# Feed-forward blocks, a gated convolution mixer and two conditioned attention layers

A Trainium2 kernel in raw Bass, and a series of changes to it. Each change is traced through the code, then its result is given.

Each engine has an `Eng` list that is replayed on its own queue; a marked operation other than a DMA adds 1 to that engine's semaphore, and later operations wait on marks that were traced before them. Weight chunks arrive by DMA in `raw` and are split into a high part `w1` and a remainder `w2`, so that a product is formed by three matmuls. Banks 0 to 3 of `ps` are handed out in turn by `take()`, banks 4 to 7 serve scores, small sums, the norm broadcast and the column sums, and `free[b]` holds the mark of a bank's last reader. `ada_sums` queues 24 small matmuls over `acc`, which `fill` issues in gaps of the TensorE work and `ada_bias` reads from bank 5. Tensors of one phase, such as those opened on `ax`, take SBUF bytes that an earlier phase released.

## The inputs

The reference program's inputs, by name, type and shape:

~~~text
x: float32 [1, 256, 1024]
meta_tokens: float32 [16, 1024]
norm_gains: float32 [1, 6, 1024]
ffn_w_in: float32 [1, 2, 1024, 5632]
ffn_w_out: float32 [1, 2, 2816, 1024]
a_w_in: float32 [1, 1024, 3088]
a_conv_w: float32 [1, 4, 1024]
a_conv_b: float32 [1, 1024]
a_gate_b: float32 [1, 16]
a_w_out: float32 [1, 1024, 1024]
b_w_in: float32 [0, 1024, 4096]
b_f_bias: float32 [0, 1024]
b_lb_raw: float32 [1, 1024]
b_g_norm: float32 [0, 1024]
b_w_out: float32 [0, 1024, 1024]
c_2: float32 [1, 1024]
w_ada_2: float32 [2, 1024, 3072]
b_ada_2: float32 [2, 3072]
pre_norm_g_2: float32 [2, 1024]
w_in_2: float32 [2, 1024, 4096]
conv_w_2: float32 [2, 3, 512]
rel_bias_2: float32 [32, 8]
w_out_2: float32 [2, 1024, 1024]
post_norm_g_2: float32 [2, 1024]
~~~

## The kernel

This version passes the check below. Parts that the changes do not touch are left out, as marked.

~~~python
from contextlib import ExitStack
from functools import partial
import numpy as np
import concourse.bass as bass
from concourse import mybir
F32 = mybir.dt.float32
F32R = mybir.dt.float32r
ALU = mybir.AluOpType
ACT = mybir.ActivationFunctionType
AX_X = mybir.AxisListType.X
P = 128
D = 1024
KT = D // P
S = 256
NMETA = 16
T = S + NMETA
DFF = 2816
NF = DFF // P
NH = 8
EPS = 1e-6
NEG = -1.0e30
CH = 1024
NB_FFN = 2 * NF + NF
NB_A = 25 + 8
NB_L = 40
NCHUNK = 2 * NB_FFN + NB_A + 2 * NB_L
NADA = 48
V_NG = 0
V_CW = V_NG + 48
V_CB = V_CW + 32
V_BADA = V_CB + 8
V_PRE = V_BADA + 48
V_POST = V_PRE + 16
V_CW2 = V_POST + 16
V_C = V_CW2 + 24
V_GB = V_C + 8
NVEC = V_GB + 2
C_ID = 0
C_ONE = C_ID + 128
C_MASK = C_ONE + 128
C_EH = C_MASK + 272
C_SEL = C_EH + 64
NCONST = C_SEL + 1024
def bucket_of(rel):
    n = np.abs(rel)
    nf = np.maximum(n, 1).astype(np.float32)
    large = 8 + (np.log(nf / np.float32(8)) / np.float32(np.log(1024 / 8)) * np.float32(8)).astype(np.int32)
    large = np.minimum(large, 15)
    return np.where(rel > 0, 16, 0) + np.where(n < 8, n, large)
# ... lines 50 to 66 left out
class Eng:
    def __init__(self, sem):
        self.sem, self.n, self.ops, self.seen = sem, 0, [], {}
    def wait(self, *marks):
        for m in marks:
            if m is not None and self.seen.get(id(m[0]), 0) < m[1]:
                self.seen[id(m[0])] = m[1]
                self.ops.append((None, m))
    def __call__(self, fn, *after):
        self.wait(*after)
        self.n += 1
        self.ops.append((fn, (self.sem, 1)))
        return (self.sem, self.n)
    def quiet(self, fn, *after):
        self.wait(*after)
        self.ops.append((fn, None))
    def dma(self, fn, mark, *after):
        self.wait(*after)
        self.ops.append((fn, (mark[0], 16)))
        return mark
    def replay(self, eng):
        for fn, m in self.ops:
            if fn is None:
                eng.wait_ge(m[0], m[1])
            elif m is None:
                fn()
            else:
                fn().then_inc(m[0], m[1])
def build(nc, xT, wst, wada, vec, cst, tab, rb, outT):
    ctx = ExitStack()
    with ctx:
        def sb(name, shape, dt=F32, c=ctx):
            return c.enter_context(nc.sbuf_tensor(name, shape, dt))
        def sem(name):
            return ctx.enter_context(nc.semaphore(name))
        NRAW, NW, NADR = 5, 5, 3
        raw = sb("raw", [P, NRAW, CH])
        w1 = sb("w1", [P, NW, CH], F32R)
        w2 = sb("w2", [P, NW, CH], F32R)
        hT = sb("hT", [P, KT, T])
        u1 = sb("u1", [P, KT, T], F32R)
        u2 = sb("u2", [P, KT, T], F32R)
        yg = sb("yg", [P, KT, T])
        sq = sb("sq", [P, 4, T])
        sqa = sb("sqa", [P, T])
        tmp = sb("tmp", [P, 4, T])
        vc = sb("vc", [P, NVEC])
        cs = sb("cs", [P, NCONST])
        gh = sb("gh", [P, 24])
        cact = sb("cact", [P, KT])
        mod = sb("mod", [P, 48])
        G2 = sb("G2", [P, 2, KT])
        GP2 = sb("GP2", [P, 2, KT])
        sst = sb("sst", [P, 4])
        rst = sb("rst", [P, 4])
        eps3 = sb("eps3", [P, 4])
        diag = sb("diag", [P, T])
        Bt = sb("Bt", [P, NH, 384])
        ps = ctx.enter_context(nc.psum_tensor("ps", [P, 8, 512], F32))
        se = {k: sem("s_" + k) for k in ("pe", "act", "dve", "pool")}
        pe, act, dve, pool = (Eng(se[k]) for k in ("pe", "act", "dve", "pool"))
        sp = Eng(None)
        s_raw = [sem(f"s_raw{i}") for i in range(NRAW)]
        s_ada = [sem(f"s_ada{i}") for i in range(NADR)]
        s_in = [sem(f"s_in{i}") for i in range(6)]
        s_x = [sem(f"s_x{i}") for i in range(4)]
        s_out, s_msk = sem("s_out"), sem("s_msk")
        ident = cs[:, C_ID:C_ID + 128]
        ones = cs[:, C_ONE:C_ONE + 128]
        drt = nc.dram_tensor("bias_rows", [NH, 129 * 513], F32)
        m_vec = sp.dma(partial(nc.sync.dma_start, vc[:, :], vec), (s_in[2], 16))
        m_x = []
        for q in range(4):
            m_x += 2 * [sp.dma(partial(nc.sync.dma_start, hT[:, 2 * q:2 * q + 2, :], xT[:, 2 * q:2 * q + 2, :]),
                               (s_x[q], 16))]
        m_cst = sp.dma(partial(nc.sync.dma_start, cs[:, 0:C_MASK], cst[:, 0:C_MASK]), (s_in[0], 16))
        st = {"load": 0, "split": 0, "use": 0}
        used, split, freed = {}, {}, {}
        landed = {}
        def load():
            c = st["load"]
            st["load"] += 1
            m = (s_raw[c % NRAW], 16 * (c // NRAW + 1))
            landed[c] = sp.dma(partial(nc.sync.dma_start, raw[:, c % NRAW, :], wst[c]), m, freed.get(c - NRAW))
        def advance(upto):
            while st["split"] <= min(upto, NCHUNK - 1):
                c = st["split"]
                st["split"] += 1
                while st["load"] < min(c + NRAW, NCHUNK):
                    load()
                r, a, b = raw[:, c % NRAW, :], w1[:, c % NW, :], w2[:, c % NW, :]
                m = act(partial(nc.scalar.copy, a, r), landed[c], used.get(c - NW))
                split[c] = freed[c] = dve(partial(nc.vector.tensor_tensor, b, r, a.bitcast(F32), ALU.subtract),
                                          m, landed[c], used.get(c - NW))
        def chunk(ahead=True):
            c = st["use"]
            st["use"] += 1
            if ahead:
                advance(c + NW - 1)
            pe.wait(split[c])
            return c
        def done_chunk(c, mark):
            used[c] = mark
        free = {b: None for b in range(8)}
        rot = [0]
        def take():
            b = rot[0] % 4
            rot[0] += 1
            return b
        def tile_products(out, c, kt, x1, x2, first, last, mark):
            o = (kt % 8) * P
            a, b = w1[:, c % NW, o:o + P], w2[:, c % NW, o:o + P]
            pe.quiet(partial(nc.tensor.matmul, out, a, x1, start=first, stop=False))
            pe.quiet(partial(nc.tensor.matmul, out, a, x2, start=False, stop=False))
            f = partial(nc.tensor.matmul, out, b, x1, start=False, stop=last)
            return pe(f) if mark else pe.quiet(f)
        HB = 3
        ready = []
        def head(x1, x2, n, high, low, order=range(KT), hook=None, nb=HB):
# ... lines 186 to 190 left out
            for i, kt in enumerate(order):
                if hook:
                    hook(i)
                o = kt * P
                pe.wait(high[kt])
                for b, c in zip(b_, c_):
                    for w in (w1, w2):
                        pe.quiet(partial(nc.tensor.matmul, ps[:, b, 0:n], w[:, c % NW, o:o + P], x1[:, kt, :],
                                         start=i == 0 and w is w1, stop=False))
                pe.wait(low[kt])
                for b, c in zip(b_, c_):
                    f = partial(nc.tensor.matmul, ps[:, b, 0:n], w1[:, c % NW, o:o + P], x2[:, kt, :], start=False,
# ... lines 203 to 209 left out
        def block(x1, x2, n, mid=None):
            if ready:
                return ready.pop(0)
            b = take()
            c = chunk()
            pe.wait(free[b])
            for kt in range(KT):
                if mid and kt == KT - 2:
                    mid()
                m = tile_products(ps[:, b, 0:n], c, kt, x1[:, kt, :], x2[:, kt, :], kt == 0, kt == KT - 1,
                                  kt == KT - 1)
            done_chunk(c, m)
            return b, m
        def row_of_tiles(n_out, n_k, x1, x2, n, evac, after):
            t = 0
            c = None
            if n_k == KT:
                head(x1, x2, n, *after)
                for j in range(n_out):
                    evac(j, *block(x1, x2, n, partial(early_sums, n) if j == n_out - 1 else None))
                return
            for j in range(n_out):
                b = take()
                pe.wait(free[b])
                for kt in range(n_k):
                    if j == n_out - 1 and kt == n_k // 2:
                        early_sums(n)
                    pe.wait(after[kt] if j == 0 else None)
                    if t % 8 == 0:
                        c = chunk()
                    end = t % 8 == 7 or kt == n_k - 1
                    m = tile_products(ps[:, b, 0:n], c, t, x1[:, kt, :], x2[:, kt, :], kt == 0, kt == n_k - 1, end)
                    if t % 8 == 7:
                        done_chunk(c, m)
                    t += 1
                evac(j, b, m)
# ... lines 246 to 248 left out
        def ada_load():
            k = ad["load"]
            ad["load"] += 1
            adr = sb_adr[k // 24]
            ada_land[k] = sp.dma(partial(nc.sync.dma_start, adr[:, k % NADR, :], wada[k]),
                                 (s_ada[k % NADR], 16 * (k // NADR + 1)), ada_used.get(k - NADR))
        def ada_step(acc, guard=None):
            k = ad["use"]
            ad["use"] += 1
            kt, third = (k % 24) // 3, k % 3
            a, w, c = acc[:, 1024 * third:1024 * third + 1024], sb_adr[k // 24][:, k % NADR, :], cact[:, kt:kt + 1]
            if kt == 0:
                m = dve(partial(nc.vector.tensor_scalar, a, w, c, None, ALU.mult), ada_land[k], m_cact, guard)
            else:
                m = dve(partial(nc.vector.scalar_tensor_tensor, a, w, c, a, ALU.mult, ALU.add), ada_land[k],
                        acc_m[third])
            ada_used[k] = acc_m[third] = m
            if ad["load"] % 24:
                ada_load()
        def ada_sums(l, acc):
            b = 5
            for n in range(24):
                ad_q.append((l, n, b, partial(nc.tensor.matmul, ps[:, b, n:n + 1], acc[:, 128 * n:128 * n + 128],
                                              ones[:, 0:1], start=True, stop=True)))
        def warm(count):
            pe.wait(free[4], m_cst)
            for _ in range(count):
                pe.quiet(partial(nc.tensor.matmul, ps[:, 4, 0:128], ones, ones, start=True, stop=True))
        def fill(count):
            for _ in range(min(count, len(ad_q))):
                l, n, b, f = ad_q.pop(0)
                if n == 0:
                    pe.wait(free[b], *acc_m.values())
                if n < 23:
                    pe.quiet(f)
                else:
                    ad["done"] = (l, b, pe(f))
        def ada_bias():
            if "done" in ad:
                l, b, m = ad.pop("done")
                free[b] = mod_m[l] = dve(partial(nc.vector.tensor_tensor, mod[:, 24 * l:24 * l + 24], ps[:, b, 0:24],
                                                 vc[:, V_BADA + 24 * l:V_BADA + 24 * l + 24], ALU.add), m, m_vec)
        ad_q = []
        mod_m = {}
        sqr = [None] * 4
        state = {"rms": None, "sqi": 0}
        def tok_tiles(n):
            return [(0, 128), (128, 256)] + ([(256, 272)] if n == T else [])
        def column_sums(src, n, first, last, *after):
            pe.wait(*after, free[7] if first else None)
            tt = tok_tiles(n)
            for j, (a, e) in enumerate(tt):
                f = partial(nc.tensor.matmul, ps[0:e - a, 7, j:j + 1], src[:, a:e], ones[:, 0:1],
                            start=(first and j == 0), stop=last, skip_group_check=True)
                m = pe(f) if j == len(tt) - 1 else pe.quiet(f)
            state["sum"] = m
            return m
        def square_beside(src, n, k, after):
            i = state["sqi"] % 4
            state["sqi"] += 1
            if k == 0:
                state["sqa"] = act(partial(nc.scalar.activation, sqa[:, 0:n], src, ACT.Square), after,
                                   state.get("sqa_read"))
                return
            q = act(partial(nc.scalar.activation, sq[:, i, 0:n], src, ACT.Square), after, sqr[i])
            if k < KT - 1:
                sqr[i] = state["sqa"] = pool(partial(nc.gpsimd.tensor_tensor, sqa[:, 0:n], sqa[:, 0:n],
                                                     sq[:, i, 0:n], ALU.add), q, state["sqa"])
            else:
                if ad_q:
                    fill(1)
                else:
                    warm(2)
                sqr[i] = column_sums(sq[:, i, :], n, False, True, q)
        def early_sums(n):
            state["sqa_read"] = column_sums(sqa, n, True, False, state["sqa"])
        def rms_broadcast(n):
            tt = tok_tiles(n)
            nt = len(tt)
            m = dve(partial(nc.vector.tensor_scalar, sst[:, 0:2], ps[:, 7, 0:2], 1.0 / D, EPS, ALU.mult, ALU.add),
                    state["sum"], state.get("pow"))
            if nt == 3:
                m = dve(partial(nc.vector.tensor_scalar, sst[0:16, 2:3], ps[0:16, 7, 2:3], 1.0 / D, EPS, ALU.mult,
                                ALU.add))
            free[7] = m
            m = state["pow"] = pool(partial(nc.gpsimd.tensor_tensor, rst[:, 0:nt], sst[:, 0:nt], eps3[:, 0:nt],
                                            ALU.pow), m, m_eps, state.get("diag"))
            if ad_q:
                fill(3)
            else:
                warm(5)
            for j, (a, e) in enumerate(tt):
                q = dve(partial(nc.vector.tensor_scalar, diag[0:e - a, a:e], cs[0:e - a, C_ID:C_ID + e - a],
                                rst[0:e - a, j:j + 1], None, ALU.mult), m, state.get("bc"))
                mm = pe(partial(nc.tensor.matmul, ps[:, 6, a:e], cs[0:e - a, C_ONE:C_ONE + 128],
                                diag[0:e - a, a:e], start=True, stop=True), q, free[6])
            ada_bias()
            state["diag"] = q
            state["bc"] = mm
            return mm
        tmpr = [None] * 4
        ustate = {"use": None}
        um, um1 = {}, {}
        def normalise(n, off, gain, shift, r_mark, h_marks, extra=None):
            out = []
            for k in range(KT):
                i = k % 4
                m = dve(partial(nc.vector.scalar_tensor_tensor,
                    tmp[:, i, 0:n], hT[:, k, off:off + n], gain(k), ps[:, 6, 0:n], ALU.mult, ALU.mult),
                    r_mark, h_marks[k], tmpr[i], extra)
                last = m
                if shift is None:
                    a = act(partial(nc.scalar.copy, u1[:, k, 0:n], tmp[:, i, 0:n]), m, ustate["use"])
                    out.append((k, i, a, None))
                else:
                    a = act(partial(nc.scalar.activation, u1[:, k, 0:n], tmp[:, i, 0:n], ACT.Identity,
                                                                  bias=shift(k)), m, ustate["use"])
                    out.append((k, i, a, shift(k)))
                um1[k] = a
                if k >= 1:
                    low(out, n)
            free[6] = last
            low(out, n)
            return None
        def low(out, n):
            k, i, a, s = out.pop(0)
            if s is None:
                m = dve(partial(nc.vector.tensor_tensor, u2[:, k, 0:n], tmp[:, i, 0:n],
                                                        u1[:, k, 0:n].bitcast(F32), ALU.subtract), a)
            else:
                m = dve(partial(nc.vector.scalar_tensor_tensor, u2[:, k, 0:n], tmp[:, i, 0:n], s,
                                                               u1[:, k, 0:n].bitcast(F32), ALU.add,
                                                               ALU.subtract), a)
            tmpr[i] = m
            um[k] = m
        def sums_of(n, off, h_marks):
            q, sl = {}, {}
            for k in range(KT):
                if k:
                    i = sl[k] = state["sqi"] % 4
                    state["sqi"] += 1
                    q[k] = act(partial(nc.scalar.activation, sq[:, i, 0:n], hT[:, k, off:off + n], ACT.Square),
                               h_marks[k], sqr[i])
                    if k < 5:
                        sqr[i] = acc = pool(partial(nc.gpsimd.tensor_tensor, sqa[:, 0:n], sqa[:, 0:n],
                                                    sq[:, i, 0:n], ALU.add), q[k], acc)
                else:
                    acc = act(partial(nc.scalar.activation, sqa[:, 0:n], hT[:, 0, off:off + n], ACT.Square),
                              h_marks[0], state.get("sqa_read"))
            a, b, c = sl[5], sl[6], sl[7]
            m = dve(partial(nc.vector.tensor_tensor, sq[:, b, 0:n], sq[:, a, 0:n], sq[:, b, 0:n], ALU.add), q[5],
                    q[6])
            m = sqr[a] = sqr[b] = dve(partial(nc.vector.tensor_tensor, sq[:, c, 0:n], sq[:, b, 0:n], sq[:, c, 0:n],
                                              ALU.add), q[7], m)
            state["sqa_read"] = column_sums(sqa, n, True, False, acc)
            sqr[c] = column_sums(sq[:, c, :], n, False, True, m)
            return rms_broadcast(n)
# ... lines 406 to 440 left out
        def ffn(n, gh_of, guard, hm, off):
# ... lines 442 to 459 left out
            def finish():
                j, m = pend.pop(0)
                i = j % 2
                a = act(partial(nc.scalar.copy, h1[:, j, :], hf[:, i, :]), m)
                hmk[j] = hfr[i] = dve(partial(nc.vector.tensor_tensor, h2[:, j, :], hf[:, i, :],
                                                                 h1[:, j, :].bitcast(F32), ALU.subtract), a)
            head(x1, x2, n, um1, um, nb=2 if n == T else HB)
            for j in range(NF):
                i = j % 2
# ... lines 469 to 471 left out
                    br_m.update(zip("rw", bias_rows()))
                bg, mg = block(x1, x2, n)
                s = free[bg] = act(partial(nc.scalar.activation, si[:, i, :], ps[:, bg, 0:n], ACT.Silu), mg, hfr[i])
                bu, mu = block(x1, x2, n)
                m = free[bu] = dve(partial(nc.vector.tensor_tensor, hf[:, i, :], si[:, i, :], ps[:, bu, 0:n],
                                                                   ALU.mult), s, mu, hfr[i])
                pend.append((j, m))
                if len(pend) > 1:
                    finish()
            ustate["use"] = mu
            finish()
            act.wait(br_m["r"])
            def evac(j, b, mk):
                square_beside(ps[:, b, 0:n], n, j, mk)
                if j < 3:
                    ada_step(acc)
                if j == 5:
                    ada_sums(0 if n == T else 1, acc)
                    fill(5)
                free[b] = ygm[j] = act(partial(nc.scalar.mul, yg[:, j, 0:n], ps[:, b, 0:n], gh_of(j)), mk, m_gh)
            ygm = {}
            row_of_tiles(KT, NF, h1, h2, n, evac, hmk)
            return add_back(n, off, ygm, hm)
        def add_back(n, off, ygm, hm, sums=False, last=False):
            r = rms_broadcast(n)
            fill(12)
            res, mul = {}, {}
            def add(k):
                eng, e = (pool, nc.gpsimd) if (sums or last) and k in (1, 3, 5) else (dve, nc.vector)
                res[k] = eng(partial(e.tensor_tensor, hT[:, k, off:off + n], hT[:, k, off:off + n],
                                     yg[:, k, 0:n], ALU.add), mul[k], hm[k])
                if sums:
                    i = state["sqi"] % 4
                    state["sqi"] += 1
                    q = act(partial(nc.scalar.activation, sq[:, i, 0:n], hT[:, k, off:off + n], ACT.Square),
                            res[k], sqr[i])
                    if k == 0:
                        warm(6)
                    sqr[i] = column_sums(sq[:, i, :], n, k == 0, k == KT - 1, q)
            for k in range(KT):
# ... lines 512 to 518 left out
        def vg(i):
            return lambda k: vc[:, V_NG + 8 * i + k:V_NG + 8 * i + k + 1]
        hm = m_x
        r = sums_of(T, 0, hm)
        advance(1)
        dve.wait(m_vec)
        normalise(T, 0, vg(0), None, r, hm)
        hm = ffn(T, lambda j: gh[:, j:j + 1], None, hm, 0)
        r = sums_of(T, 0, hm)
        normalise(T, 0, vg(2), None, r, hm)
        ax = ExitStack()
        zp = sb("zp", [P, 2, T + 3], F32, ax)
        cv = sb("cv", [P, 2, T], F32, ax)
        qk = sb("qk", [P, 8, T], F32, ax)
        vT = sb("vT", [P, 2, T], F32, ax)
        Vs = sb("Vs", [P, 3, NH, P], F32, ax)
        Wt = sb("Wt", [P, 2, 416], F32, ax)
        SW = sb("SW", [P, 2, 416], F32, ax)
        og = sb("og", [P, NH, S], F32, ax)
        y1 = sb("y1", [P, NH, S], F32R, ax)
        y2 = sb("y2", [P, NH, S], F32R, ax)
        g8 = sb("g8", [8, 6, T], F32, ax)
        rows = sb("rows", [8, 5, S], F32, ax)
# ... lines 542 to 546 left out
        act.wait(pe_done)
        dve.wait(pe_done)
        x1, x2 = u1[:, :, :], u2[:, :, :]
        mz = dve(partial(nc.vector.memset, zp[:, :, 0:3], 0.0))
        act.wait((dve.sem, dve.n))
        head(x1, x2, T, um1, um)
        b, m = block(x1, x2, T)
        gi, fx_, t1, t2, Fc, on = (g8[:, i, :] for i in range(6))
        m_gi = dve(partial(nc.vector.tensor_scalar, gi, ps[0:8, b, 0:T], vc[0:8, V_GB:V_GB + 1], None, ALU.add), m)
        m_f0 = free[b] = dve(partial(nc.vector.tensor_copy, fx_, ps[32:40, b, 0:T]), m)
        cw = lambda tap, j: vc[:, V_CW + 8 * tap + j:V_CW + 8 * tap + j + 1]
        zr = [None, None]
        cvr = [None, None]
        qkm = {}
        vr = [None, None]
        Vm = {}
        def v_transpose(h, mv):
            i = h % 2
            bt = take() if h == NH - 1 else 4 + i
            pe.wait(mv, free[bt])
            for j, (a, e) in enumerate(tok_tiles(T)):
                f = (partial(nc.tensor.transpose, ps[0:e - a, bt, 128 * j:128 * j + 128],
                                                               vT[:, i, a:e], ident))
                m = pe(f) if j == 2 else pe.quiet(f)
            vr[i] = m
            dve(partial(nc.vector.tensor_copy, Vs[:, 0:2, h, :],
                                              ps[:, bt, 0:256].rearrange("p (j v) -> p j v", v=128)), m)
            free[bt] = Vm[h] = dve(partial(nc.vector.tensor_copy, Vs[0:16, 2, h, :], ps[0:16, bt, 256:384]))
        gm = {}
        def log_gates(stage):
            if stage == 0:
                m = dve(partial(nc.vector.tensor_scalar, fx_, fx_, vc[0:8, V_GB + 1:V_GB + 2], None, ALU.add), m_f0)
                gm["ab"] = act(partial(nc.scalar.activation, t1, fx_, ACT.Abs), m)
            elif stage == 1:
                m = act(partial(nc.scalar.activation, t2, t1, ACT.Exp, scale=-1.0), gm["ab"])
                gm["l"] = act(partial(nc.scalar.activation, t1, t2, ACT.Ln, bias=cs[0:8, C_ONE:C_ONE + 1]), m)
            elif stage == 2:
                m = dve(partial(nc.vector.scalar_tensor_tensor, t2, fx_, 0.0, t1, ALU.min, ALU.subtract), gm["l"])
# ... lines 585 to 587 left out
                gm["M"] = dve(partial(nc.vector.tensor_tensor_scan, t2, on, t1, 0.0, ALU.mult, ALU.max), m)
            else:
                gm["nM"] = dve(partial(nc.vector.tensor_scalar, rows[:, 0, :], t2[:, 16:T], -1.0, None, ALU.mult),
                               gm["M"])
                gm["m"] = dve(partial(nc.vector.tensor_tensor, rows[:, 1, :], Fc[:, 16:T], t2[:, 16:T], ALU.add),
                              gm["M"])
        pend_s, pend_v = [], []
        for j in range(8):
            i = j % 2
# ... lines 597 to 603 left out
            b, m = block(x1, x2, T)
            if pend_v:
                v_transpose(*pend_v.pop())
            mv = free[b] = act(partial(nc.scalar.copy, vT[:, i, :], ps[:, b, 0:T]), m, vr[i])
            if 2 <= j < 6:
# ... lines 609 to 615 left out
        def gate_block(h):
            b, m = block(x1[:, :, 16:T], x2[:, :, 16:T], S)
            ogm[h] = free[b] = act(partial(nc.scalar.activation, og[:, h, :], ps[:, b, 0:S], ACT.Tanh, scale=0.5), m)
# ... lines 619 to 627 left out
        COL = [(0, 0, 256, 128), (256, 112, 256, 128), (400, 240, 256, 16)]
# ... lines 629 to 631 left out
        dve.wait(m_msk)
        def weights(h, b0=4, b1=5):
            i = h % 2
            mb = pe(partial(nc.tensor.matmul, ps[:, b0, 0:S], cs[0:8, C_SEL + 128 * h:C_SEL + 128 * h + 128],
                            rows[:, 0, :], start=True, stop=True), m_nM, free[b0])
            hb, hp = h // 2, 64 * (h % 2)
            pe.wait(free[b1], qkm[hb], qkm[4 + hb])
            for j, (o, ta, te, np_) in enumerate(COL):
                ms = pe(partial(nc.tensor.matmul, ps[0:np_, b1, o:o + te - ta],
                                qk[hp:hp + 64, 4 + hb, 128 * j:128 * j + np_],
                                qk[hp:hp + 64, hb, 16 + ta:16 + te], start=True, stop=True))
            dve(partial(nc.vector.tensor_tensor, Wt[:, i, 0:256], ps[:, b0, 0:256], mk[:, 16:272], ALU.add), mb,
                wtr[i])
            dve(partial(nc.vector.tensor_tensor, Wt[:, i, 256:400], ps[:, b0, 112:256], mk[:, 0:144], ALU.add))
            mw = free[b0] = dve(partial(nc.vector.tensor_tensor, Wt[0:16, i, 400:416], ps[0:16, b0, 240:256],
                                       mk[0:16, 0:16], ALU.add))
            for j, (o, ta, te, np_) in enumerate(COL):
                w = Wt[0:np_, i, o:o + te - ta]
                me = act(partial(nc.scalar.activation, w, w, ACT.Exp, bias=acol[0:np_, j, h:h + 1]), mw, m_ac)
            dve(partial(nc.vector.scalar_tensor_tensor, SW[:, i, 0:400], ps[:, b1, 0:400], 0.125, Wt[:, i, 0:400],
                        ALU.mult, ALU.mult), ms, me, swr[i])
            swm[h] = free[b1] = wtr[i] = dve(partial(nc.vector.scalar_tensor_tensor,
                SW[0:16, i, 400:416], ps[0:16, b1, 400:416], 0.125, Wt[0:16, i, 400:416], ALU.mult, ALU.mult))
        def sums_over_keys(h):
            i, half = h % 2, h // nh_
            pe.wait(swm[h], Vm[h], free[6])
            for j, (o, ta, te, np_) in enumerate(COL):
                mn = pe(partial(nc.tensor.matmul, ps[:, 6, ta:te], Vs[0:np_, j, h, :], SW[0:np_, i, o:o + te - ta],
                                start=j == 0, stop=j == 2))
            numm[h] = free[6] = act(partial(nc.scalar.copy, numT[:, h, 0:S], ps[:, 6, 0:S]), mn)
            pe.wait(free[7] if h % nh_ == 0 else None)
            for j, (o, ta, te, np_) in enumerate(COL):
                md = pe(partial(nc.tensor.matmul, ps[0:8, 7, S * half + ta:S * half + te],
                                cs[0:np_, C_EH + 8 * h:C_EH + 8 * h + 8], SW[0:np_, i, o:o + te - ta],
                                start=h % nh_ == 0 and j == 0, stop=h % nh_ == nh_ - 1 and j == 2,
                                skip_group_check=True))
            swr[i] = md
            if h % nh_ == nh_ - 1:
                return md
        def denominators(half, md):
            np_ = nh_ * (half + 1)
            r = rows[0:np_, 2 + half, :]
            m = free[7] = act(partial(nc.scalar.activation, r, ps[0:np_, 7, S * half:S * half + S], ACT.Abs), md)
            if half:
                m = dve(partial(nc.vector.tensor_copy, rows[0:nh_, 3, :], rows[0:nh_, 4, :]), m)
            else:
                m = dve(partial(nc.vector.tensor_copy, rows[0:nh_, 4, :], r), m)
            m = dve(partial(nc.vector.tensor_tensor, r, r, rows[0:np_, 1, :], ALU.max), m, m_em)
            return dve(partial(nc.vector.reciprocal, r, r), m)
        def output(h, m_r):
            bb, half = 4 + h % 2, h // nh_
            np_ = nh_ * (half + 1)
            mb = pe(partial(nc.tensor.matmul, ps[:, bb, 0:S], cs[0:np_, C_SEL + 128 * h:C_SEL + 128 * h + 128],
                            rows[0:np_, 2 + half, :], start=True, stop=True), m_r, free[bb])
            m = free[bb] = dve(partial(nc.vector.scalar_tensor_tensor,
                numT[:, h, 0:S], numT[:, h, 0:S], 0.5, ps[:, bb, 0:S], ALU.mult, ALU.mult), mb, numm[h])
            m = dve(partial(nc.vector.scalar_tensor_tensor,
                og[:, h, :], og[:, h, :], 1.0, numT[:, h, 0:S], ALU.add, ALU.mult), m, ogm[h])
            a = act(partial(nc.scalar.copy, y1[:, h, :], og[:, h, :]), m)
            pend_y.append((h, a))
            yw1[h] = a
            if len(pend_y) > 1:
                low_y()
        def low_y():
            h, a = pend_y.pop(0)
            yw[h] = dve(partial(nc.vector.tensor_tensor, y2[:, h, :], og[:, h, :], y1[:, h, :].bitcast(F32),
                                ALU.subtract), a)
        pend_y, yw1 = [], {}
        weights(0, 7, 6)
        gate_block(0)
        weights(1)
        m_r0 = None
        for h in range(NH):
            if 0 < h < NH - 1:
                weights(h + 1)
            if h < NH - 1:
                gate_block(h + 1)
            if h == 0:
                v_transpose(*pend_v.pop())
            md = sums_over_keys(h)
            if h == nh_ - 1:
                m_r0 = denominators(0, md)
            if nh_ <= h < NH - 1:
                output(h - nh_, m_r0)
        ustate["use"] = swr[1]
        output(3, m_r0)
        m_r1 = denominators(1, md)
        low_y()
        ygm = {}
        def last_outputs(i):
            if i == 3:
                output(4, m_r1)
                output(5, m_r1)
            elif 4 <= i < 6:
                output(i + 2, m_r1)
            elif i == 6:
                low_y()
        def evac_mix(gain):
            def evac(j, b, mk_):
                square_beside(ps[:, b, 0:S], S, j, mk_)
                free[b] = ygm[j] = act(partial(nc.scalar.mul, yg[:, j, 0:S], ps[:, b, 0:S], gain(j)), mk_)
            return evac
        row_of_tiles(KT, KT, y1, y2, S, evac_mix(vg(3)), (yw1, yw, range(KT), last_outputs))
        hm = add_back(S, 16, ygm, hm, sums=True)
        r = rms_broadcast(S)
        normalise(S, 16, vg(4), None, r, hm)
        guard = (pe.sem, pe.n)
        hm = ffn(S, lambda j: gh[:, 8 + j:9 + j], guard, hm, 16)
        def layer(l, hm):
            dve.wait(mod_m[l])
            m_G = dve(partial(nc.vector.scalar_tensor_tensor,
                G2[:, l, :], mod[:, 24 * l + 8:24 * l + 16], 1.0, vc[:, V_PRE + 8 * l:V_PRE + 8 * l + 8],
                ALU.add, ALU.mult))
            m_G = dve(partial(nc.vector.tensor_tensor,
                GP2[:, l, :], mod[:, 24 * l + 16:24 * l + 24], vc[:, V_POST + 8 * l:V_POST + 8 * l + 8], ALU.mult))
            r = sums_of(S, 16, hm) if l == 0 else rms_broadcast(S)
            normalise(S, 16, lambda k: G2[:, l, k:k + 1], lambda k: mod[:, 24 * l + k:24 * l + k + 1], r, hm,
                      m_G)
            lx = ExitStack()
            qk = sb(f"qk{l}", [P, 8, S], F32, lx)
            Vt = sb(f"Vt{l}", [P, 2, 512], F32, lx)
            sg = sb(f"sg{l}", [P, 4, S], F32, lx)
            Sb = sb(f"Sb{l}", [P, 2, 2, S], F32, lx)
            PT = sb(f"PT{l}", [P, 2, 2, S], F32, lx)
            st_ = sb(f"st{l}", [P, 2, 6], F32, lx)
            at = sb(f"at{l}", [P, 2, S], F32, lx)
            cu = sb(f"cu{l}", [P, S + 2], F32, lx)
            cw_ = sb(f"cw{l}", [P, 5, S], F32, lx)
            m1 = sb(f"m1{l}", [P, 8, S], F32R, lx)
            m2 = sb(f"m2{l}", [P, 8, S], F32R, lx)
            lx.close()
            pool.wait((pe.sem, pe.n))
            g = (pe.sem, pe.n)
            act.wait(g)
            dve.wait(g)
            act.wait((dve.sem, dve.n))
            dve.wait((act.sem, act.n))
            x1, x2 = u1[:, :, 0:S], u2[:, :, 0:S]
            qm, ex, nrm, ptm, mx, mx1 = {}, {}, {}, {}, {}, {}
            head(x1, x2, S, um1, um)
            for j in range(8):
                b, m = block(x1, x2, S)
                qm[j] = free[b] = act(partial(nc.scalar.copy, qk[:, j, :], ps[:, b, 0:S]), m)
            pe.wait(free[5], free[6])
            for c4 in range(4):
                c = chunk()
                for kk in range(2):
                    kt = 2 * c4 + kk
                    a, bw = w1[:, c % NW, 512 * kk:512 * kk + 512], w2[:, c % NW, 512 * kk:512 * kk + 512]
                    for tt in range(2):
                        for n_, (xx, ww) in enumerate(((x1, a), (x1, bw), (x2, a))):
                            f = (partial(nc.tensor.matmul,
                                ps[:, 5 + tt, :], xx[:, kt, 128 * tt:128 * tt + 128], ww,
                                start=kt == 0 and n_ == 0, stop=kt == 7 and n_ == 2))
                            end = tt == 1 and n_ == 2 and kk == 1
                            m = pe(f) if end else pe.quiet(f)
                done_chunk(c, m)
            mV = act(partial(nc.scalar.copy, Vt[:, 0, :], ps[:, 5, :]), m)
            mV = act(partial(nc.scalar.copy, Vt[:, 1, :], ps[:, 6, :]), m)
            free[5] = free[6] = mV
            sbr, ptr = [None, None], [None, None]
            def silu2(dst, b, m, w, wr=None):
                a = act(partial(nc.scalar.activation, w, ps[:, b, 0:S], ACT.Tanh, scale=0.5), m, wr)
                q = free[b] = dve(partial(nc.vector.scalar_tensor_tensor, dst, w, 1.0, ps[:, b, 0:S], ALU.add,
                                                                         ALU.mult), a)
                return q
            def scores(h):
                i = h % 2
                hb, hp = h // 2, 64 * (h % 2)
                pe.wait(free[4], qm[hb], qm[4 + hb])
                for t in range(2):
                    ms = pe(partial(nc.tensor.matmul,
                        ps[:, 4, S * t:S * t + S], qk[hp:hp + 64, hb, 128 * t:128 * t + 128],
                        qk[hp:hp + 64, 4 + hb, :], start=True, stop=True))
                dve.wait(ms, sbr[i], br_m["w"])
                dve(partial(nc.vector.scalar_tensor_tensor, Sb[:, i, 0, :], ps[:, 4, 0:S], 0.125,
# ... lines 808 to 810 left out
                m = dve(partial(nc.vector.tensor_reduce, st_[:, i, 0:2], Sb[:, i, :, :], AX_X, ALU.max,
                                                        negate=True), m)
                for t in range(2):
                    e = act(partial(nc.scalar.activation, Sb[:, i, t, :], Sb[:, i, t, :], ACT.Exp,
# ... lines 815 to 817 left out
            def weights2(h):
                i = h % 2
                r_ = dve(partial(nc.vector.reciprocal, st_[:, i, 4:6], st_[:, i, 2:4]), ex[h])
                for t in range(2):
                    nrm[h] = pool(partial(nc.gpsimd.tensor_scalar, Sb[:, i, t, :], Sb[:, i, t, :],
                                         st_[:, i, 4 + t:5 + t], None, ALU.mult), r_)
            def transposes(h):
                i = h % 2
                pe.wait(free[5], nrm[h])
                for j in range(2):
                    for t in range(2):
                        mt = pe(partial(nc.tensor.transpose,
                            ps[:, 5, S * j + 128 * t:S * j + 128 * t + 128], Sb[:, i, t, 128 * j:128 * j + 128],
                            ident))
# ... lines 832 to 835 left out
            def values(h):
                i, hp = h % 2, 64 * (h % 2)
                pe.wait(ptm[h], mV, free[6] if hp == 0 else None)
                for j in range(2):
                    mo = pe(partial(nc.tensor.matmul, ps[hp:hp + 64, 6, 0:S], Vt[:, j, 64 * h:64 * h + 64],
                                                         PT[:, i, j, :], start=j == 0, stop=j == 1))
                ptr[i] = mo
                if hp:
                    k = h // 2
                    dve.wait(mx.get(k - 2))
                    m = free[6] = dve(partial(nc.vector.scalar_tensor_tensor,
                        at[:, k % 2, :], sg[:, k, :], 0.5, ps[:, 6, 0:S], ALU.mult, ALU.mult), mo, sgm[k])
                    todo.append(partial(split_mix, k, at[:, k % 2, :], m))
            def split_mix(k, src, m):
                a = act(partial(nc.scalar.copy, m1[:, k, :], src), m)
                mx1[k] = a
                mx[k] = pool(partial(nc.gpsimd.tensor_tensor, m2[:, k, :], src, m1[:, k, :].bitcast(F32),
                                     ALU.subtract), a)
                return mx[k]
# ... lines 855 to 858 left out
            def split_conv(j, m):
                cm["x"] = split_mix(4 + j, cw_[:, 2, :], m)
            wr = None
            first = [2 * h for h in range(NH)]
            for at_ in range(21):
# ... lines 864 to 897 left out
                else:
                    dve.wait(cm.get("p"))
                    wr = silu2(cw_[:, 3, :], b, m, cw_[:, 4, :], wr)
                    m = cm["p"] = pool(partial(nc.gpsimd.tensor_tensor, cw_[:, 2, :], cw_[:, 2, :], cw_[:, 3, :],
# ... lines 902 to 916 left out
            def _(e):
                sp.replay(e)
            @blk.tensor
            def _(e):
                pe.replay(e)
            @blk.vector
            def _(e):
                dve.replay(e)
            @blk.scalar
            def _(e):
                act.replay(e)
            @blk.gpsimd
            def _(e):
                pool.replay(e)
def kernel(x, meta_tokens, norm_gains, ffn_w_in, ffn_w_out, a_w_in, a_conv_w, a_conv_b, a_gate_b, a_w_out,
# ... lines 932 to 935 left out
    A = np.asarray
    def cols(w):
        w = A(w)
        n = w.shape[1] // P
        return w.reshape(KT, P, n, P).transpose(2, 1, 0, 3).reshape(n, P, CH)
    def tiles(w):
        w = A(w)
        k = w.shape[0] // P
        t = w.reshape(k, P, KT, P).transpose(2, 0, 1, 3).reshape(k * KT // 8, 8, P, P)
        return t.transpose(0, 2, 1, 3).reshape(-1, P, CH)
    def ffn_chunks(i):
        g = cols(A(ffn_w_in)[0, i])
        gu = np.stack([g[:NF], g[NF:]], 1).reshape(2 * NF, P, CH)
        return [gu, tiles(A(ffn_w_out)[0, i])]
# ... lines 950 to 967 left out
    def col(v):
        v = A(v)
        return v.reshape(-1, P).T
# ... lines 971 to 981 left out
    aps = [nc.dram_tensor(k, list(v.shape), F32, kind="ExternalInput").ap() for k, v in arrays.items()]
    out = nc.dram_tensor("outT", [P, KT, S], F32, kind="ExternalOutput").ap()
# ... lines 984 to 988 left out
~~~

## The check

Each version is built for the chip and then run in the instruction-level simulator with its race detector on. The run must end, and the outputs must be finite and agree with the reference within bounds. A version can fail by a data race (a PSUM bank conflict among them), a semaphore race, a deadlock, NaN or inf, wrong values, a read of memory that it has not written, or a refusal by the build. The simulator fills memory that was never written with NaN and refuses most reads of bytes that still belong to an earlier tile.

## Change 1, to the kernel above

~~~diff
--- before.py
+++ after.py
@@ -120,7 +120,6 @@
         sst = sb("sst", [P, 4])
         rst = sb("rst", [P, 4])
         eps3 = sb("eps3", [P, 4])
-        diag = sb("diag", [P, T])
         Bt = sb("Bt", [P, NH, 384])
         ps = ctx.enter_context(nc.psum_tensor("ps", [P, 8, 512], F32))
         se = {k: sem("s_" + k) for k in ("pe", "act", "dve", "pool")}
@@ -332,18 +331,15 @@
                                 ALU.add))
             free[7] = m
             m = state["pow"] = pool(partial(nc.gpsimd.tensor_tensor, rst[:, 0:nt], sst[:, 0:nt], eps3[:, 0:nt],
-                                            ALU.pow), m, m_eps, state.get("diag"))
+                                            ALU.pow), m, m_eps, state.get("bc"))
             if ad_q:
-                fill(3)
+                fill(2)
             else:
-                warm(5)
+                warm(3)
             for j, (a, e) in enumerate(tt):
-                q = dve(partial(nc.vector.tensor_scalar, diag[0:e - a, a:e], cs[0:e - a, C_ID:C_ID + e - a],
-                                rst[0:e - a, j:j + 1], None, ALU.mult), m, state.get("bc"))
-                mm = pe(partial(nc.tensor.matmul, ps[:, 6, a:e], cs[0:e - a, C_ONE:C_ONE + 128],
-                                diag[0:e - a, a:e], start=True, stop=True), q, free[6])
+                mm = pe(partial(nc.tensor.matmul, ps[:, 6, a:e], rst[0:e - a, j:j + 1].broadcast_to([e - a, P]),
+                                cs[0:e - a, C_ID:C_ID + e - a], start=True, stop=True), m, free[6])
             ada_bias()
-            state["diag"] = q
             state["bc"] = mm
             return mm
         tmpr = [None] * 4
@@ -487,7 +483,7 @@
                     ada_step(acc)
                 if j == 5:
                     ada_sums(0 if n == T else 1, acc)
-                    fill(5)
+                    fill(7)
                 free[b] = ygm[j] = act(partial(nc.scalar.mul, yg[:, j, 0:n], ps[:, b, 0:n], gh_of(j)), mk, m_gh)
             ygm = {}
             row_of_tiles(KT, NF, h1, h2, n, evac, hmk)
~~~

The change removes `diag`, forms the bank 6 broadcast by a matmul of a broadcast `rst` column against the identity, and alters three `fill` and `warm` counts. Two things are to be checked: whether that product puts each token's factor on all partitions, with `rst` held until `state["bc"]`, and whether the `fill` calls still issue all 24 `ada_sums` matmuls before `acc` and bank 5 are reused.

The stationary operand is `rst[0:e - a, j:j + 1].broadcast_to([e - a, P])` and the moving one is the identity's first `e - a` rows and columns. A matmul is `lhsT.T @ rhs` (the Trainium skill, "TensorE: Matmul & The Clock Gate"), so element (m, t) is the sum over k of `rst[k, j]` times I[k, t], which is `rst[t, j]` for each of the 128 values of m. Every tile starts its own columns, so none accumulates. The matmul waits on `m`, the pow that fills `rst`; the next pow waits on `state.get("bc")`, the last of these matmuls. `rst` therefore holds until it is read.

After `ada_sums` the printed calls issue 7 at `j == 5`, 1 in `square_beside` at `k` 7, 2 in `rms_broadcast`, 12 in `add_back`, and 2 in the `rms_broadcast` of the next `sums_of`: 24. The matmul with `n` 23 is marked, and `ada_bias` in that same `rms_broadcast` waits for it. This precedes the tensors opened on `ax` or `lx` and the next transposes and scores in bank 5.

Verdict: it passes the check.

Result: the version passed the check.

## Change 2, to the kernel above

~~~diff
--- before.py
+++ after.py
@@ -744,7 +744,7 @@
                 ALU.add, ALU.mult))
             m_G = dve(partial(nc.vector.tensor_tensor,
                 GP2[:, l, :], mod[:, 24 * l + 16:24 * l + 24], vc[:, V_POST + 8 * l:V_POST + 8 * l + 8], ALU.mult))
-            r = sums_of(S, 16, hm) if l == 0 else rms_broadcast(S)
+            r = sums_of(S, 16, hm)
             normalise(S, 16, lambda k: G2[:, l, k:k + 1], lambda k: mod[:, 24 * l + k:24 * l + k + 1], r, hm,
                       m_G)
             lx = ExitStack()
~~~

The change makes both layers compute their pre-norm sums with `sums_of`, where the second layer had called `rms_broadcast` on sums already in bank 7. Two things are to be checked: whether the first `column_sums` of `sums_of` starts bank 7 afresh, so no earlier sums enter the result, and whether `state["sqa_read"]` and `sqr` cover the last readers of `sqa` and `sq` before they are rewritten.

`sums_of` first calls `column_sums(sqa, n, True, False, acc)`. With `n` equal to S there are two token tiles, each on 128 partitions, in columns 0 and 1 of bank 7. Only `j` 0 has `start` true. The Trainium skill, "PSUM — Partial Sum Buffer", says this clears the written bits of the whole bank over the written quadrants, so column 1 is overwritten too. The second `column_sums` has `first` false and adds to these fresh sums. `free[7]` covers the earlier DVE read, and `rms_broadcast` waits on the new `state["sum"]`, so older sums do not enter.

`sqa` is summed by TensorE in `early_sums` and in `sums_of`, and both store the mark in `state["sqa_read"]`; the Square that rewrites `sqa` waits on it. In `add_back` with `sums`, each `sq` slot gets `sqr[i] = column_sums(...)`. In `sums_of` every Square into slot `i` waits on `sqr[i]`, first that mark and, when `k` 5 to 7 reuse three slots, the Pool add that read them. Every rewrite follows its last reader.

Verdict: it passes the check.

Result: the version passed the check.

## Change 3, on top of change 1

~~~diff
--- before.py
+++ after.py
@@ -483,7 +483,7 @@
                     ada_step(acc)
                 if j == 5:
                     ada_sums(0 if n == T else 1, acc)
-                    fill(7)
+                    fill(5)
                 free[b] = ygm[j] = act(partial(nc.scalar.mul, yg[:, j, 0:n], ps[:, b, 0:n], gh_of(j)), mk, m_gh)
             ygm = {}
             row_of_tiles(KT, NF, h1, h2, n, evac, hmk)
~~~

The change lowers the `fill` count at `j == 5` in the `evac` of `ffn` from 7 to 5, leaving the other `fill` calls alone. Two things are to be checked: whether all 24 matmuls queued by `ada_sums` are issued before the bytes of `acc` go to later tensors, and whether bank 5 has no other writer between the first of them and the read in `ada_bias`.

In the first `ffn`, `ada_sums` queues 24 matmuls. The printed calls then issue 5 at `j == 5`, 1 in `square_beside` at `k` 7, 2 in `rms_broadcast`, 12 in `add_back`, and 2 in the `rms_broadcast` of `sums_of(T, 0, hm)`: 22. Those with `n` 22 and 23 stay in `ad_q`. Only `n` 23 sets `ad["done"]`, so `ada_bias` does nothing. The tensors on `ax` are then opened over the released bytes, `g8` among them, and `m_gi` writes `g8`. The next printed `fill` is the `fill(1)` of `square_beside` at `k` 7 under `evac_mix`. Its matmul reads `acc[:, 2816:2944]`, bytes that by then are open to the tensors on `ax`.

Bank 5 is a second fault. Before that point `v_transpose` for head 1 writes its columns 0 to 255 and erases the 22 sums already there, and `weights(1)` later writes its columns 0 to 399. Those sums would be read only by `ada_bias`, after the matmul with `n` 23, so the read of `acc` is met first. A chip would be harmed as well, since the contraction over partitions can take in what a later tensor wrote there.

Verdict: it reads memory that it has not written, or goes out of bounds.

Result: the version read memory that it had not written, or went out of bounds.

~~~text
RuntimeError: Attempt to read data for sbuf tensor acc_272 (id: 30) accessed memory that's potentially conflicting with
  - g8 (line 99, 
~~~
